# A change to a kernel

A Trainium2 kernel in raw Bass. Each change is traced through the code before it is run; then its result is given, and at the end why.

## The inputs

From the reference program:

~~~python
D_MODEL = 1024
BATCH = 1
SEQ = 256
DEPTH = 2
HEAD_DIM = 64
MEM_DIM = D_MODEL // 4
MEM_HEADS = MEM_DIM // HEAD_DIM
MEM_LEN = 256
FOX_DIM = D_MODEL - MEM_DIM
FOX_HEADS = FOX_DIM // HEAD_DIM
CONV_DIM = D_MODEL - MEM_DIM
CONV_WIDTH = 31
Q_BLOCK = 128
D_FF = ((8 * D_MODEL // 3 + 127) // 128) * 128
N_EXPERTS = 8
TOP_K = 2
EXPERT_FF = 7 * D_MODEL // 2
EXPERT_BLOCK = 128
N_FOX = (DEPTH + 1) // 2
N_CONV = DEPTH // 2
EPS = 1e-6
NEG_INF = -1e30
DEPTH_2 = 1
CHUNK = 64
N_DIFF_HEADS = 4
N_SB_HEADS = 8
DIFF_WIDTH = N_DIFF_HEADS * 2 * HEAD_DIM
SB_WIDTH = N_SB_HEADS * HEAD_DIM
MIX_WIDTH = DIFF_WIDTH + SB_WIDTH
IN_WIDTH = 3 * MIX_WIDTH
D_FF_2 = 4 * D_MODEL
ROPE_THETA = 10000.0
NORM_EPS = 1e-6
N_MOD = 6
_drawn_inputs = setup_inputs
def setup_inputs(seed=0):
    out = dict(first_inputs(seed))
    for name, value in second_inputs(seed + 1).items():
        if name != "x":
            out[name + "_2"] = value
    return out
def setup_inputs(seed=0):
    import zlib
    import numpy as np
    out = dict(_drawn_inputs(seed))
    spreads = {}
    factors = {'norm_mix': 3.631,
     'norm_mem': 8.0,
     'g_mq': 8.0,
     'g_mk': 8.0,
     'fox_g_q': 8.0,
     'fox_g_k': 7.895,
     'conv_b_in': 3.987,
     'conv_dw_b': 3.052,
     'conv_ln_g': 4.541,
     'conv_ln_b': 5.178,
     'ada_b_2': 3.416,
     'mix_norm_g_2': 8.0,
     'lambda_q1_2': 8.0,
     'lambda_k1_2': 8.0,
     'lambda_k2_2': 8.0,
     'diff_subln_g_2': 158.892,
     'ffn_norm_g_2': 18.603,
     'final_norm_g_2': 23.795}
    for name, (base, spread) in spreads.items():
        noise = np.random.default_rng([zlib.crc32(name.encode()), seed]).standard_normal(out[name].shape)
        drawn = base * np.exp(spread * noise) if base else spread * noise
        out[name] = __import__('jax').numpy.asarray(drawn.astype(out[name].dtype))
    for name, factor in factors.items():
        out[name] = (out[name] * factor).astype(out[name].dtype)
    return out
~~~

## The kernel

This version passes the check below. Parts that the changes do not touch are left out, as marked.

~~~python
from contextlib import ExitStack
import numpy as np
import concourse.bass as bass
from concourse import mybir
F32 = mybir.dt.float32
F32R = mybir.dt.float32r
I32 = mybir.dt.int32
U32 = mybir.dt.uint32
ALU = mybir.AluOpType
ACT = mybir.ActivationFunctionType
AX_X = mybir.AxisListType.X
P = 128
D = 1024
KT = D // P
T = 256
TT = T // P
# ... lines 17 to 20 left out
MEM = MEM_HEADS * HD
# ... lines 22 to 44 left out
    return max(n for n, (chunk, _) in enumerate(order) if chunk == c) + 1
# ... lines 46 to 53 left out
MAXBLK = E + EXTRA
# ... lines 55 to 62 left out
C_ID, C_HEAD, C_ONES = 0, P, 2 * P
C_EPS = 3 * P
C_ROT = C_EPS + 1
# ... lines 66 to 117 left out
FF0_CH = FF0 // T
FF2_CH = FF2 // T
# ... lines 120 to 140 left out
UNITS_A = (["mk0", "mv0", "mq0"] + [f"{w}{j}" for j in range(3) for w in ("fq", "fk", "fv")]
           + [f"fo{j}" for j in range(4)] + FF0_ORDER + ["mk1", "mv1", "mq1"] + CI_ORDER
           + [f"co{j}" for j in range(4)])
UNITS_B = ([f"{w}{j}" for j in range(2) for w in ("sq", "sk", "sv")] + [f"{w}{j}" for w in ("dk", "dq", "dv")
           for j in range(2)] + [f"wo{j}" for j in range(4)]
           + ffn_order(FF2_CH, ("a",), "b"))
UNITS = UNITS_A + UNITS_B
NUMBER = {name: n for n, name in enumerate(UNITS)}
SPLIT = [name for name in UNITS if not name.startswith("ada")]
POS = {name: p for p, name in enumerate(SPLIT)}
# ... lines 151 to 158 left out
POS0 = len([name for name in UNITS_A if name in POS])
MOE_ORDER = [(name[0], int(name[1:]), half) for name in ffn_order(MOE_CH, ("g", "u"), "d") for half in range(2)]
MOE_UNITS = len(MOE_ORDER)
ACT_TURN = MOE_ORDER.index(("d", 0, 0))
assert MOE_UNITS % RAW == 0 and MOE_UNITS % SPL == 0
MOE_USES = {6: ["T0", "T2", "T4", "T6", "G1"], 7: ["T1", "T3", "T5", "G0"]}
MOE_BANK = {use: (b, len(uses), j) for b, uses in MOE_USES.items() for j, use in enumerate(uses)}
class Sessions:
    def __init__(self):
        self.fills, self.drains, self.at = [0] * 8, [0] * 8, {}
    def add(self, name, bank, own_signal=False, own_drain=False):
        assert name not in self.at, name
        self.at[name] = (bank, self.fills[bank] + 1, self.drains[bank])
        if not own_drain:
            self.drains[bank] += 1
        if not own_signal:
            self.fills[bank] += 1
def build(nc, x_dram, mem_dram, c_dram, cst_dram, cols_dram, main_dram, moe_dram, out):
    ctx = ExitStack()
    with ctx:
# ... lines 179 to 181 left out
        def sem(name):
            if name not in sems:
                sems[name] = ctx.enter_context(nc.semaphore(name))
            return sems[name]
# ... lines 186 to 192 left out
        hT = sb("hT", [P, KT, T])
        big = sb("big", [P, 8192])
        sqz = sb("sqz", [P, 2048])
# ... lines 196 to 218 left out
        kept = sb("kept", [P, 2, TT])
# ... lines 220 to 235 left out
        def cc(at, n=P):
            return cst[:, at:at + n]
        ident, headones, ones, rot = cc(C_ID), cc(C_HEAD), cc(C_ONES), cc(C_ROT)
# ... lines 239 to 241 left out
        def view(at, a, b, base=None):
# ... lines 243 to 255 left out
        mv1 = view(6400, TT, MEM)
# ... lines 257 to 259 left out
        y_tok = big[:, 2048:3072]
# ... lines 261 to 263 left out
        y_kept = y_got[0]
        sq4 = big[:, 5888:7936]
        sel = view(5120, TT, CAP)
        scat = big[:, 5376:5376 + T]
# ... lines 268 to 293 left out
        ps = ctx.enter_context(nc.psum_tensor("ps", [P, 8, 512], F32))
# ... lines 295 to 299 left out
        S = Sessions()
# ... lines 301 to 317 left out
        def add_maps(kinds):
            first = len(maps)
# ... lines 320 to 386 left out
        S.add("mcum", 5)
        for j in range(2):
            S.add(f"gather{j}", MOE_BANK[f"G{j}"][0], own_drain=True)
        before_moe = list(S.drains)
        for j in range(4):
            S.add(f"scat{j}", (6, 7, 4, 5)[j])
        S.add("scatT", 1)
        S.add("nsum5", 0)
        S.add("nrms5", 0, own_drain=True)
        S.add("idle_mix2", 7, own_signal=True, own_drain=True)
        ROPED = ("dk0", "dk1", "dq0", "dq1")
        WIN = UNITS_B[:12]
        ROT_AT = {14: 0, 17: 1, 19: 2, 21: 3}
# ... lines 400 to 442 left out
        def bank(name):
            return ps[:, S.at[name][0], :]
        def claim(pe, name):
            b, _, k = S.at[name]
            if k:
                pe.wait_ge(sem(f"drained{b}"), k)
        def wait_filled(eng, name):
            b, k, _ = S.at[name]
            eng.wait_ge(sem(f"filled{b}"), k)
        def wait_drained(eng, name):
            b, _, k = S.at[name]
            eng.wait_ge(sem(f"drained{b}"), k + 1)
        def filled(name):
            return sem(f"filled{S.at[name][0]}")
# ... lines 457 to 462 stand in the diff
            eng.wait_ge(sem("unit_done"), past_moe(POS[name] + 1, nb))
        def wait_loaded(eng, n, nb=None):
            turns = 16 * (n // RAW + 1)
            eng.wait_ge(sem(f"ring_loaded{n % RAW}"), turns if nb is None else nb * (16 * MOE_UNITS // RAW) + turns)
        RAW_STREAM = {name: r for r, name in enumerate(
            ("mem0", "x", "ffn0", "mem1", "mix1", "ffn1", "mix2", "ffn2", "final"))}
        SPLIT_STREAM = {name: s for s, name in enumerate(("mem0", "x", "ffn0", "mem1", "mix1", "mix2", "ffn2"))}
        def wait_raw(eng, name, k=KT - 1):
            eng.wait_ge(sem("norm_raw"), KT * RAW_STREAM[name] + k + 1)
        def wait_hi(eng, name, k=KT - 1):
            eng.wait_ge(sem("norm_hi"), KT * SPLIT_STREAM[name] + k + 1)
        POOL_TILES = {"mem0": 0, "x": 0, "ffn0": 0, "mem1": KT, "mix1": 0, "mix2": 0, "ffn2": 0}
        def wait_lo(eng, name, k=None):
            before = list(POOL_TILES)[:SPLIT_STREAM[name]]
            by_pool, mine = sum(POOL_TILES[b] for b in before), POOL_TILES[name]
            if mine and (k is None or k < mine):
                eng.wait_ge(sem("norm_lo_pool"), by_pool + (mine if k is None else k + 1))
            if mine < KT and (k is None or k >= mine):
                eng.wait_ge(sem("norm_lo_dve"), KT * len(before) - by_pool + (KT if k is None else k + 1) - mine)
        block = ctx.enter_context(nc.Block())
        @block.sync
        def _(sp):
            def load(n, nb=None):
# ... lines 486 to 493 left out
                src = main_dram[n:n + 1, :, :].rearrange("a p f -> p (a f)")
                sp.dma_start(raw[:, n % RAW, :], src).then_inc(sem(f"ring_loaded{n % RAW}"), 16)
            def load_expert(j, e):
                s = (U0 + j) % RAW
                src = moe_dram[e, j:j + 1, :, :].rearrange("a b p f -> p (a b f)")
# ... lines 499 to 517 left out
            for j in range(MOE_UNITS):
                sp.wait_ge(sem("lo_ready"), POS0 + j - RAW + 1)
                load_expert(j, slice(0, 1))
                if j == 20:
                    sp.wait_ge(sem("x_scattered"), 16 * 2 * TT)
                    sp.dma_start(x_blk, x_rows[1:2, :, :].rearrange("a p f -> p (a f)")).then_inc(sem("x_loaded"), 16)
            sp.wait_ge(sem("moe_plan"), 2)
            nb = sp.value_load(nbt[0:1, 0:1], min_val=E, max_val=MAXBLK)
            last = sp.value_load(nbt[0:1, 1:2], min_val=E - 1, max_val=MAXBLK - 1)
            with sp.Fori(0, last) as i:
                e = sp.value_load(etab[0:1, bass.ds(i + 1, 1)], min_val=0, max_val=E - 1)
                for j in range(MOE_UNITS):
                    sp.wait_ge(sem("lo_ready"), i * MOE_UNITS + POS0 + MOE_UNITS + j - RAW + 1)
                    load_expert(j, bass.ds(e, 1))
                    if j == 12:
                        sp.wait_ge(sem("moe_y"), i * 2 + 3)
                        sp.dma_start(y_rows[bass.ds(i, 1), :, :].rearrange("a p f -> p (a f)"),
                                     y_tok).then_inc(sem("y_stored"), 16)
                    if j == 20:
                        b, per, use = MOE_BANK["G1"]
                        sp.wait_ge(sem(f"moe_filled{b}"), i * per + use + 1)
                        sp.dma_start(x_blk, x_rows[bass.ds(i + 2, 1), :, :].rearrange("a p f -> p (a f)")).then_inc(
# ... lines 540 to 551 stand in the diff
                pool.memset(keys[:, :, :], 0.0).then_inc(sem(name), 1)
            def subtract_hi(name, src=normed):
                for k in range(POOL_TILES[name]):
                    wait_hi(pool, name, k)
                    pool.tensor_tensor(xl[:, k, :], src[:, k, :], xh[:, k, :].bitcast(F32),
# ... lines 557 to 610 left out
            pool.memset(y_tok[:, 0:1], 0.0).then_inc(sem("moe_y"), 1)
            pool.memset(marks[:, 0:1], 0.0).then_inc(sem("y_stored"), 1)
# ... lines 613 to 631 left out
            last = pool.value_load(nbt[0:1, 1:2], min_val=E - 1, max_val=MAXBLK - 1)
            pool.wait_ge(sem("x_scattered"), 16 * 2 * TT)
            pool.wait_ge(sem("moe_kept"), 2)
            pool.wait_ge(sem("y_stored"), last * 16 + 1)
# ... lines 636 to 650 left out
                                   ALU.add).then_inc(sem("y_kept"), 1)
# ... lines 652 to 670 left out
        def _(act):
# ... lines 672 to 676 left out
            def split_hi(p, nb=None):
                n = NUMBER[SPLIT[p]]
                wait_loaded(act, n, nb)
                if p >= SPL:
                    wait_done(act, SPLIT[p - SPL], nb)
                act.activation(wh[:, p % SPL, :], raw[:, n % RAW, :], ACT.Copy).then_inc(sem("hi_ready"), 1)
            def split_after(name, nb=None):
                p = POS[name] + SPL
                if p >= len(SPLIT):
                    return
                if nb is None and p >= POS0:
                    wait_loaded(act, U0 + p - POS0)
                    wait_done(act, name)
                    act.activation(wh[:, p % SPL, :], raw[:, (U0 + p - POS0) % RAW, :],
                                   ACT.Copy).then_inc(sem("hi_ready"), 1)
                else:
                    split_hi(p, nb)
            def square(src, dst, j):
                act.activation(dst[:, 512 * j:512 * j + 512], pair_of(src, j), ACT.Square).then_inc(sem("norm_sq"), 1)
# ... lines 696 to 708 left out
            def norm_hi(name, src=normed):
                for k in range(KT):
                    wait_raw(act, name, k)
                    act.activation(xh[:, k, :], src[:, k, :], ACT.Copy).then_inc(sem("norm_hi"), 1)
            def norm_hi_shifted(name, at):
                for k in range(KT):
                    wait_raw(act, name, k)
                    act.activation(xh[:, k, :], normed[:, k, :], ACT.Identity,
                                   bias=mod[:, at + k:at + k + 1]).then_inc(sem("norm_hi"), 1)
# ... lines 718 to 814 left out
            def attention(rng, meanwhile=None, before=None):
                n, a0 = len(rng), rng[0]
                for i in range(n + PV_LAG + 1):
# ... lines 818 to 839 left out
                                       ACT.Copy).then_inc(sem("mix_hi"), 1)
                    if meanwhile:
# ... lines 842 to 855 stand in the diff
                wait_drained(act, name)
                act.activation(ah[:, c % 2, :], sg[:, c % 2, :], ACT.Copy).then_inc(sem("hid_hi"), 1)
            for name in ffn_order(FF0_CH, ("g", "u"), "d"):
# ... lines 859 to 867 left out
                if name == f"u{FF0_CH - 1}":
                    norm_hi("mem1")
            wait_lo(act, "mem1")
            warm(ACT.Sqrt)
            for j in range(4):
# ... lines 873 to 880 stand in the diff
            values_out("mv1", mv1)
# ... lines 882 to 884 left out
            def diagonals(first, last):
                for n in range(first, last):
# ... lines 887 to 962 left out
            act.wait_ge(sem("rms"), BY_TOKEN.index(4) + 1)
# ... lines 964 to 971 left out
                act.activation(four_of(xgh, j), bank(f"gather{j}"), ACT.Copy).then_inc(sem("gather_hi"), 1)
# ... lines 973 to 979 stand in the diff
                    act.wait_ge(sem("unit_done"), past(MOE_UNITS) + POS0 + j + 1)
                    act.activation(wh[:, p % SPL, :], raw[:, n % RAW, :], ACT.Copy).then_inc(sem("hi_ready"), 1)
                def turned_hi(c):
                    b, per, use = MOE_BANK[f"T{c}"]
                    act.wait_ge(sem(f"moe_filled{b}"), past(per) + use + 1)
                    act.activation(ah[:, c % 2, :], ps[:, b, :], ACT.Copy).then_inc(sem("moe_hid_hi"), 1)
                for j in range(first, end):
                    kind, c, half = MOE_ORDER[j]
                    if kind == "g" and half == 1:
                        act.wait_ge(sem("unit_done"), past(MOE_UNITS) + POS0 + j + 1)
# ... lines 990 to 996 stand in the diff
                        b, per, use = MOE_BANK[f"G{half}"]
                        act.wait_ge(sem(f"moe_filled{b}"), past(per) + use + 1)
                        act.activation(four_of(xgh, half), ps[:, b, :], ACT.Copy).then_inc(sem("gather_hi"), 1)
            def block_out(past):
                act.wait_ge(sem("y_stored"), past(16) + 1)
                for g in range(2):
                    act.activation(y_tok[:, 512 * g:512 * g + 512], ps[:, 4 + g, :],
                                   ACT.Copy).then_inc(sem("moe_y"), 1)
            block_units(0, ACT_TURN, lambda per: 0)
            with act.Fori(0, last) as i:
                warm(ACT.Silu)
                block_units(ACT_TURN, MOE_UNITS, lambda per: i * per)
# ... lines 1009 to 1015 stand in the diff
                wait_drained(act, f"scat{j}")
# ... lines 1017 to 1022 stand in the diff
                if kind == "sq":
                    wait_done(act, name, nb)
                    act.activation(pair_of(qT, 2 + j), bank(name), ACT.Copy, scale=SCALE).then_inc(drained(name), 1)
                elif kind == "sk":
                    wait_done(act, name, nb)
                    src = bank(name).rearrange("p (a b) -> p a b", a=2)
                    act.activation(kz[0:HD, 8 + 4 * j:12 + 4 * j:2, :], src[0:HD, :, :], ACT.Copy)
                    act.activation(kz[HD:P, 9 + 4 * j:12 + 4 * j:2, :], src[HD:P, :, :],
# ... lines 1031 to 1095 left out
            sub_sd(3)
            sub_hi(2)
# ... lines 1098 to 1111 stand in the diff
                if name[0] == "a":
                    hidden_hi(c, name)
            warm(ACT.Sqrt)
            for j in range(4):
                wait_drained(act, f"down2_{j}")
                square(hT, sqz, j)
            norm_sd_by_token(7)
        @block.tensor
        def _(pe):
# ... lines 1121 to 1126 left out
            def weights(name, k, nb=None):
                pe.wait_ge(sem("lo_ready"), past_moe(POS[name] + 1, nb))
                s = POS[name] % SPL
                return [w[:, s, :].rearrange("p (k n) -> p k n", k=k) for w in (wh, wl)]
            def turn(name, pieces):
                claim(pe, name)
                for at, src in pieces:
                    ins = pe.transpose(bank(name)[:, at:at + P], src, ident)
                ins.then_inc(filled(name), 1)
            def norm_sum(k, src=sqz):
                claim(pe, f"nsum{k}")
                for j in range(KT):
                    if j % 2 == 0:
# ... lines 1140 to 1157 stand in the diff
                pe.wait_ge(sem("rms"), BY_TOKEN.index(k) + 1)
                claim(pe, f"nrms{k}")
                for t in range(TT):
                    ins = pe.transpose(bank(f"nrms{k}")[:, P * t:P * t + P], rcol[:, t:t + 1].broadcast_to([P, P]), ident)
                ins.then_inc(filled(f"nrms{k}"), 1)
                if idle:
                    keep_running(idle, 12)
            def head_sum(k):
# ... lines 1166 to 1172 left out
                ins.then_inc(filled(f"qsum{k}"), 1)
# ... lines 1174 to 1182 left out
            def by_channels(name, nb=None, ready=None, half_done=None):
# ... lines 1184 to 1194 left out
                ins.then_inc(sem("unit_done"), 1)
            def arriving(stream):
                return lambda k: wait_lo(pe, stream, k)
            def by_tokens(name, nb=None, half_done=None):
                h, l = weights(name, KT, nb)
                claim(pe, name)
                for t in range(TT):
                    for k in range(KT):
                        c = slice(P * t, P * t + P)
                        ins = exact(bank(name)[:, T * t:T * t + T], (xh[:, k, c], xl[:, k, c]), (h[:, k, :], l[:, k, :]),
                                    k == 0, k == KT - 1)
                    if half_done and t == 0:
                        half_done()
                ins.then_inc(sem("unit_done"), 1)
            def by_heads(name, w, n, stream):
                claim(pe, name)
                for k in range(KT):
# ... lines 1212 to 1218 stand in the diff
                h, l = weights(name, 2, nb)
                pe.wait_ge(sem("hid_lo"), count)
                a = [t[:, c % 2, :].rearrange("p (k n) -> p k n", k=2) for t in (ah, al)]
                for o in range(KT):
                    for k in range(2):
                        n = slice(P * o, P * o + P)
# ... lines 1225 to 1230 stand in the diff
                for _ in range(n):
                    pe.transpose(bank(name)[:, 0:P], ident, ident)
            claim(pe, "idle_start")
            pe.wait_ge(sem("idle_tile"), 1)
            for _ in range(20):
                mm(bank("idle_start")[:, 0:P], idle_tile, idle_tile, start=True, stop=True)
            pe.wait_ge(sem("ld_cst"), 16)
            norm_sum(0)
# ... lines 1239 to 1243 left out
            mm(bank("lam")[:, 0:2], ones, lam[:, 0:2], start=True, stop=True).then_inc(filled("lam"), 1)
# ... lines 1245 to 1303 left out
                    ins.then_inc(sem("unit_done"), 1)
# ... lines 1305 to 1339 left out
            def attention(rng, meanwhile=None):
                n, a0 = len(rng), rng[0]
                for i in range(n + PV_LAG):
# ... lines 1343 to 1356 left out
                    if 0 <= i - PV_LAG < n:
# ... lines 1358 to 1365 left out
                        last = m["kind"] != "diff" or a % 2 == 1
                        mm(o[:, 0:T], m["v"][0], pT[:, 0:T], start=not second, stop=False, skip_group_check=True)
                        if m["kind"] == "mem":
                            ins = mm(o[:, 0:T], m["v"][1], pT[:, T:2 * T], start=False, stop=last,
                                     skip_group_check=True)
                        else:
                            ins = mm(o[:, P:T], m["v"][1], pT[:, T:T + P], start=False, stop=last,
                                     skip_group_check=True)
# ... lines 1374 to 1377 left out
            for name in ffn_order(FF0_CH, ("g", "u"), "d"):
                c = int(name[1:])
                if name[0] == "d":
# ... lines 1381 to 1389 stand in the diff
                by_channels(name)
# ... lines 1391 to 1395 left out
            def convolve(first, last):
                for n in range(first, last):
# ... lines 1398 to 1407 left out
            def co_part(name, k0, outs, rows=None):
                h, l = weights(name, 2)
                first, last = name == "co0", name == "co3"
# ... lines 1411 to 1419 left out
            def lnvar(cs):
                for c in cs:
                    pe.wait_ge(sem("ln_sq"), c + 1)
                    ins = mm(bank("lnvar")[:, 0:T], ones, sqz[:, T * c:T * c + T], start=(c == 0), stop=(c == CT - 1),
                             skip_group_check=True)
# ... lines 1425 to 1451 left out
                ins.then_inc(sem("unit_done"), 1)
# ... lines 1453 to 1455 left out
                pe.wait_ge(sem("norm_sq"), 4 * k + j + 1)
# ... lines 1457 to 1460 left out
            def router_pair(j):
# ... lines 1462 to 1465 left out
                for k in (2 * j, 2 * j + 1):
                    ins = mm(bank("router")[0:E, 0:T], router_w[:, k, :], hT[:, k, :], start=(k == 0), stop=(k == KT - 1),
                             skip_group_check=True)
# ... lines 1469 to 1493 left out
            mm(b[:, 2 * E:3 * E], ones, M[:, E:2 * E], start=False, stop=True,
               skip_group_check=True).then_inc(filled("mcum"), 1)
            def gather(psum, j):
                for c in range(4):
                    for t in range(TT):
                        ins = mm(psum[:, CAP * c:CAP * c + CAP], z_tok[:, t, P * (4 * j + c):P * (4 * j + c) + P],
# ... lines 1500 to 1504 left out
            for j in range(2):
                claim(pe, f"gather{j}")
                gather(bank(f"gather{j}"), j).then_inc(filled(f"gather{j}"), 1)
            pe.wait_ge(sem("moe_plan"), 2)
            nb = pe.value_load(nbt[0:1, 0:1], min_val=E, max_val=MAXBLK)
            def tokens_of_earlier_blocks(psum, j):
                for c in range(2):
# ... lines 1512 to 1519 stand in the diff
                    ins = mm(psum[:, T * c:T * c + T], y_tok[:, P * o:P * o + P], scat, start=False, stop=True,
                             skip_group_check=True)
                return ins
            for b in (0, 1, 2, 3, 6, 7):
                pe.wait_ge(sem(f"drained{b}"), before_moe[b])
            with pe.Fori(0, nb) as i:
                def unit(j, k):
                    p = POS0 + j
                    pe.wait_ge(sem("lo_ready"), i * MOE_UNITS + p + 1)
                    return [w[:, p % SPL, :].rearrange("p (k n) -> p k n", k=k) for w in (wh, wl)]
                def spare(use):
                    b, per, at = MOE_BANK[use]
                    pe.wait_ge(sem(f"moe_drained{b}"), i * per + at + 1)
                    return ps[:, b, :], sem(f"moe_filled{b}")
                def spare_drained(use):
                    b, per, at = MOE_BANK[use]
                    pe.wait_ge(sem(f"moe_drained{b}"), i * per + at + 2)
                def turned(c):
                    pe.wait_ge(sem("moe_prod"), i * MOE_CH + c + 1)
                    psum, done = spare(f"T{c}")
# ... lines 1540 to 1542 left out
                def next_rows(g):
                    psum, done = spare(f"G{g}")
# ... lines 1545 to 1548 left out
                for j, (kind, c, half) in enumerate(MOE_ORDER):
# ... lines 1550 to 1564 left out
                                pe.wait_ge(sem("moe_y"), i * 2 + 1)
# ... lines 1566 to 1574 left out
                    ins.then_inc(sem("unit_done"), 1)
                    if (kind, half) == ("g", 1) and c >= 1:
                        turned(c - 1)
                    if (kind, c) == ("d", MOE_CH - 2):
                        if half == 0:
                            turned(MOE_CH - 1)
                            pe.wait_ge(sem("x_loaded"), i * 16 + 16)
                        next_rows(half)
            for b in (6, 7):
                pe.wait_ge(sem(f"moe_drained{b}"), nb * len(MOE_USES[b]) + 1)
            pe.wait_ge(sem("last_sel"), 1)
            turn("scatT", [(P * t, last_sel[:, t, :]) for t in range(TT)])
            pe.wait_ge(sem("y_kept"), TT)
            for j in range(4):
                if j == 2:
                    pe.wait_ge(sem("moe_y"), nb * 2 + 1)
                claim(pe, f"scat{j}")
                tokens_of_earlier_blocks(bank(f"scat{j}"), j)
            wait_drained(pe, "scatT")
            for j in range(4):
                scatter(bank(f"scat{j}"), j).then_inc(filled(f"scat{j}"), 1)
            norm_sum_by_token(5, "idle_mix2")
            def sb_scores(g):
                for name in (f"sq{g // 2}", f"sk{g // 2}"):
                    wait_drained(pe, name)
                for i in pair(g):
                    s, k, q = bank(f"sbs{i}"), kz[:, 8 + i, :], qT[:, 4 + i // 2, :]
                    claim(pe, f"sbs{i}")
                    mm(s[:, 0:T], k[:, 0:P], q, start=True, stop=True)
                    mm(s[:, T:T + P], k[:, P:T], q[:, P:T], start=True, stop=True).then_inc(filled(f"sbs{i}"), 1)
            def sb_suffix(g):
                for i in pair(g):
# ... lines 1607 to 1611 left out
                    mm(x[:, T:T + P], sufx, m[:, T:T + P], start=True, stop=True,
                       skip_group_check=True).then_inc(filled(f"sbx{i}"), 1)
            def sb_out(g):
                wait_drained(pe, f"sv{g // 2}")
                claim(pe, f"sbo{g}")
                for i in pair(g):
# ... lines 1618 to 1621 left out
                    mm(o[:, P:T], v[1], sb_a[:, i % 2, T:T + P], start=False, stop=True,
                       skip_group_check=True).then_inc(sem("sb_pv"), 1)
# ... lines 1624 to 1693 left out
            wo_part("wo2", SB_ROWS, (1,), first=True)
            sub_spread(3)
            for name in ("wo0", "wo1", "wo2"):
                wo_part(name, DIFF_ROWS).then_inc(sem("unit_done"), 1)
            wo_part("wo3", (*SB_ROWS, *DIFF_ROWS), first=True).then_inc(sem("unit_done"), 1)
            norm_sum_by_token(6, "idle_ffn2")
# ... lines 1700 to 1706 stand in the diff
        @block.vector
        def _(dve):
# ... lines 1709 to 1720 left out
            def split_lo(p, nb=None):
                n = NUMBER[SPLIT[p]]
                dve.wait_ge(sem("hi_ready"), past_moe(p + 1, nb))
                rest(wl[:, p % SPL, :], raw[:, n % RAW, :], wh[:, p % SPL, :]).then_inc(sem("lo_ready"), 1)
            def split_after(name, nb=None):
                p = POS[name] + SPL
                if p >= len(SPLIT):
                    return
                if nb is None and p >= POS0:
                    dve.wait_ge(sem("hi_ready"), p + 1)
                    rest(wl[:, p % SPL, :], raw[:, (U0 + p - POS0) % RAW, :],
                         wh[:, p % SPL, :]).then_inc(sem("lo_ready"), 1)
                else:
                    split_lo(p, nb)
# ... lines 1735 to 1886 left out
            def attention(rng, meanwhile=None, beside=None):
                n, a0 = len(rng), rng[0]
                for i in range(n + PV_LAG + 1):
# ... lines 1890 to 1918 left out
                    if 0 <= i - PV_LAG - 1 < n and (i - PV_LAG - 1) % 2 == 1:
# ... lines 1920 to 1924 left out
                        else:
                            dve.wait_ge(sem("mix_hi"), g + 1)
# ... lines 1927 to 1941 stand in the diff
            def modulation(j):
# ... lines 1943 to 1951 left out
            for name in ffn_order(FF0_CH, ("g", "u"), "d"):
# ... lines 1953 to 1958 left out
                n = NUMBER[SPLIT[POS[name] + SPL]] + 1
                while UNITS[n] not in POS:
                    modulation(int(UNITS[n][3:]))
                    n += 1
                if name == "g1":
                    dve.wait_ge(sem("ld_mem1"), 16)
                    wait_lo(dve, "ffn0")
                    norm_raw(mem1, gains(V_MEM + 8), rn_mem[:, :])
# ... lines 1967 to 1972 stand in the diff
            link(V.tensor_tensor(mod[:, :], mod[:, :], cols[:, V_ADA:V_ADA + 48], ALU.add))
# ... lines 1974 to 2117 left out
            V.tensor_scalar(klast[:, :, :], kcol[:, :, :], pexp[:, 9:10], None, ALU.subtract).then_inc(sem("moe_last"), 1)
            for j in range(2):
# ... lines 2120 to 2126 stand in the diff
            V.tensor_copy(yidx[:, :, :], kfl[:, :, :]).then_inc(sem("moe_kept"), 1)
            dve.wait_ge(sem("moe_plan"), 2)
            nb = dve.value_load(nbt[0:1, 0:1], min_val=E, max_val=MAXBLK)
            with dve.Fori(0, nb) as i:
                def split_next(j):
                    n, p = U0 + j + SPL, POS0 + j + SPL
                    dve.wait_ge(sem("hi_ready"), i * MOE_UNITS + p + 1)
                    rest(wl[:, p % SPL, :], raw[:, n % RAW, :], wh[:, p % SPL, :]).then_inc(sem("lo_ready"), 1)
                def turned_lo(c):
# ... lines 2136 to 2141 stand in the diff
                        dve.wait_ge(sem("moe_silu"), i * MOE_CH + c + 1)
                        V.tensor_tensor(sg[:, c % 2, :], sg[:, c % 2, :], ps[:, 2 * (c % 2) + 1, :],
# ... lines 2144 to 2150 stand in the diff
                        b = MOE_BANK[f"G{half}"][0]
                        dve.wait_ge(sem("gather_hi"), i * 2 + 2 + half + 1)
                        rest(four_of(xgl, half), ps[:, b, :], four_of(xgh, half)).then_inc(sem(f"moe_drained{b}"), 1)
            wait_filled(dve, "scatT")
            V.tensor_copy(scat, bank("scatT")[:, 0:T]).then_inc(drained("scatT"), 1)
# ... lines 2156 to 2164 stand in the diff
            def rope(r):
                j = r % 2
# ... lines 2167 to 2274 left out
            def gated_residual(name, j, at):
                for t in range(2):
                    o = 2 * j + t
# ... lines 2278 to 2288 stand in the diff
            for name in ffn_order(FF2_CH, ("a",), "b"):
                c = int(name[1:])
                if name[0] == "a":
                    wait_done(dve, name, nb)
                    if c >= 2:
                        dve.wait_ge(sem("hid_lo"), FF0_CH + c - 1)
# ... lines 2295 to 2303 stand in the diff
def units_by_columns(w):
    return w.reshape(KT, P, -1, T).transpose(2, 1, 0, 3).reshape(-1, P, UW)
def units_by_rows(w):
    return w.reshape(-1, 2, P, D).transpose(0, 2, 1, 3).reshape(-1, P, UW)
def main_units(A):
    fox, kv, win = A["fox_w_in"][0], A["w_mem_kv"], A["w_in_2"][0]
    by_name = {}
    def put(prefixes, units):
        per = len(units) // len(prefixes)
# ... lines 2313 to 2336 left out
    for j, (kind, c, half) in enumerate(MOE_ORDER):
# ... lines 2338 to 2350 left out
    for at, name in ((V_MIX, "norm_mix"), (V_MEM, "norm_mem"), (V_FFN, "norm_ffn"), (V_CB, "conv_b_in"),
                     (V_DWB, "conv_dw_b"), (V_LNG, "conv_ln_g"), (V_LNB, "conv_ln_b"), (V_MIX2, "mix_norm_g_2"),
                     (V_FFN2, "ffn_norm_g_2"), (V_FIN2, "final_norm_g_2"), (V_SUB, "diff_subln_g_2"),
                     (V_ADA, "ada_b_2"), (V_TAP, "conv_dw")):
        put(at, A[name])
    for at, name in ((V_FGQ, "fox_g_q"), (V_FGK, "fox_g_k"), (V_GMQ, "g_mq"), (V_GMK, "g_mk")):
# ... lines 2357 to 2382 left out
~~~

## The check

Each version is built for the chip and then run in the instruction-level simulator with its race detector on. The run must end, and the outputs must be finite and agree with the reference within bounds. A version can fail by a data race, a semaphore race, a deadlock, NaN or inf, wrong values, a read of memory that it has not written, or a refusal by the build. The simulator fills memory that was never written with NaN and refuses most reads of bytes that still belong to an earlier tile.

## Change 1, to the kernel above

~~~diff
--- before.py
+++ after.py
@@ -457,6 +457,14 @@
         def drained(name):
             return sem(f"drained{S.at[name][0]}")
         BY_TOKEN = (2, 4, 5, 6, 7)
+        SQ_ADDS = [(2, 1), (2, 2), (3, 1), (3, 2), (3, 3), (5, 1), (6, 1), (6, 2), (7, 1)]
+        SUM_PAIRS = {2: (0, 3), 5: (2, 0, 3), 6: (0, 3), 7: (0, 2, 3)}
+        def squares_in(eng, k, j):
+            added = [n for n, (norm, _) in enumerate(SQ_ADDS) if norm == k]
+            if j == 0 and added:
+                eng.wait_ge(sem("sq_added"), added[-1] + 1)
+            else:
+                eng.wait_ge(sem("norm_sq"), 4 * k + j + 1)
         def past_moe(count, nb):
             return count if nb is None else nb * MOE_UNITS + count
         def wait_done(eng, name, nb=None):
@@ -540,12 +548,10 @@
                             sem("x_loaded"), 16)
             for n in range(U0, len(UNITS)):
                 load(n, nb)
-            for half in range(2):
-                k = KT // 2 * half
-                wait_raw(sp, "final", k + KT // 2 - 1)
-                sp.dma_start(out[:, T * k:T * (k + KT // 2)],
-                             sqz[:, T * k:T * (k + KT // 2)]).then_inc(sem("stored"), 16)
-            sp.wait_ge(sem("stored"), 32)
+            for k in range(0, KT, 2):
+                wait_raw(sp, "final", k + 1)
+                sp.dma_start(out[:, T * k:T * (k + 2)], sqz[:, T * k:T * (k + 2)]).then_inc(sem("stored"), 16)
+            sp.wait_ge(sem("stored"), 16 * KT // 2)
         @block.gpsimd
         def _(pool):
             def zero_keys(keys, name):
@@ -842,14 +848,16 @@
                         meanwhile(i)
             split_after("fo0")
             warm(ACT.Sqrt)
-            for j in range(4):
+            split_after("fo1")
+            for j in range(3):
                 wait_drained(act, f"fo{j}")
                 square(hT, sqz, j)
-                if 0 < j < 3:
-                    split_after(f"fo{j}")
+            split_after("fo2")
+            wait_drained(act, "fo3")
+            square(hT, sqz, 3)
             norm_sd_by_token(2)
+            norm_hi("ffn0")
             split_after("fo3")
-            norm_hi("ffn0")
             act.wait_ge(sem("ld_c"), 16)
             act.activation(c_row, c_row, ACT.Silu).then_inc(sem("c_ready"), 1)
             def hidden_hi(c, name):
@@ -873,8 +881,8 @@
                 wait_drained(act, f"down0_{j}")
                 square(hT, sqz, j)
             qk_square(8)
+            split_after("mk1")
             norm_sd(3, rn)
-            split_after("mk1")
             wait_done(act, "mv1")
             norm_hi("mix1")
             split_after("mv1")
@@ -973,7 +981,7 @@
             act.wait_ge(sem("moe_plan"), 2)
             nb = act.value_load(nbt[0:1, 0:1], min_val=E, max_val=MAXBLK)
             last = act.value_load(nbt[0:1, 1:2], min_val=E - 1, max_val=MAXBLK - 1)
-            def block_units(first, end, past):
+            def block_units(first, end, past, beyond=True):
                 def split_next(j):
                     n, p = U0 + j + SPL, POS0 + j + SPL
                     act.wait_ge(sem(f"ring_loaded{n % RAW}"), past(16 * MOE_UNITS // RAW) + 16 * (n // RAW + 1))
@@ -990,7 +998,8 @@
                         act.activation(sg[:, c % 2, :], ps[:, 2 * (c % 2), :], ACT.Silu).then_inc(sem("moe_silu"), 1)
                     if (kind, c, half) == ("d", MOE_CH - 2, 0):
                         turned_hi(MOE_CH - 1)
-                    split_next(j)
+                    if beyond or j < MOE_UNITS - 1:
+                        split_next(j)
                     if kind == "g" and half == 1 and c >= 1:
                         turned_hi(c - 1)
                     if (kind, c) == ("d", MOE_CH - 2):
@@ -1009,7 +1018,7 @@
                 block_units(0, 3, lambda per: i * per + per)
                 block_out(lambda per: i * per)
                 block_units(3, ACT_TURN, lambda per: i * per + per)
-            block_units(ACT_TURN, MOE_UNITS, lambda per: last * per)
+            block_units(ACT_TURN, MOE_UNITS, lambda per: last * per, beyond=False)
             block_out(lambda per: last * per)
             warm(ACT.Sqrt)
             for j in range(4):
@@ -1017,6 +1026,7 @@
                 square(hT, sqz, j)
             norm_sd_by_token(5)
             norm_hi_shifted("mix2", 0)
+            split_hi(POS[UNITS_B[2]], nb)
             act.wait_ge(sem("keys_zeroed"), 2)
             def taken(name):
                 kind, j = name[:2], int(name[2])
@@ -1098,14 +1108,19 @@
             sub_hi(3)
             wait_done(act, "wo0", nb)
             split_after("wo0", nb)
-            for j in range(4):
+            wait_drained(act, "wo0")
+            square(hT, sqz, 0)
+            wait_done(act, "wo1", nb)
+            split_after("wo1", nb)
+            for j in (1, 2):
                 wait_drained(act, f"wo{j}")
                 square(hT, sqz, j)
-                if 0 < j < 3:
-                    split_after(f"wo{j}", nb)
+            split_after("wo2", nb)
+            wait_drained(act, "wo3")
+            square(hT, sqz, 3)
             norm_sd_by_token(6)
+            norm_hi_shifted("ffn2", 24)
             split_after("wo3", nb)
-            norm_hi_shifted("ffn2", 24)
             for name in ffn_order(FF2_CH, ("a",), "b"):
                 c = int(name[1:])
                 split_after(name, nb)
@@ -1140,18 +1155,19 @@
                         pe.wait_ge(sem("norm_sq"), 4 * k + j // 2 + 1)
                     ins = mm(bank(f"nsum{k}")[:, 0:T], ones, src[:, T * j:T * j + T], start=(j == 0), stop=(j == KT - 1))
                 ins.then_inc(filled(f"nsum{k}"), 1)
-            def add_by_token(k, c, src):
+            def add_by_token(k, c, src, first=0, last=KT - 1):
                 for t in range(TT):
                     at = T * c + P * t
-                    ins = mm(bank(f"nsum{k}")[:, t:t + 1], src[:, at:at + P], ones[:, 0:1], start=(c == 0 and t == 0),
-                             stop=(c == KT - 1), skip_group_check=True)
+                    ins = mm(bank(f"nsum{k}")[:, t:t + 1], src[:, at:at + P], ones[:, 0:1], start=(c == first and t == 0),
+                             stop=(c == last), skip_group_check=True)
                 return ins
             def norm_sum_by_token(k, idle):
                 claim(pe, f"nsum{k}")
-                for c in range(KT):
-                    if c % 2 == 0:
-                        pe.wait_ge(sem("norm_sq"), 4 * k + c // 2 + 1)
-                    ins = add_by_token(k, c, sqz)
+                pairs = SUM_PAIRS[k]
+                for j in pairs:
+                    squares_in(pe, k, j)
+                    for c in (2 * j, 2 * j + 1):
+                        ins = add_by_token(k, c, sqz, 2 * pairs[0], 2 * pairs[-1] + 1)
                 ins.then_inc(filled(f"nsum{k}"), 1)
                 if idle:
                     keep_running(idle, 2)
@@ -1212,7 +1228,7 @@
                     wait_raw(pe, stream, k)
                     ins = mm(bank(name)[0:n, 0:T], w[:, k, :], normed[:, k, :], start=(k == 0), stop=(k == KT - 1))
                 ins.then_inc(filled(name), 1)
-            def down(name, acc, c, last, count, nb=None):
+            def down(name, acc, c, last, count, nb=None, pair_done=None):
                 if c == 0:
                     for j in range(4):
                         claim(pe, f"{acc}{j}")
@@ -1225,6 +1241,8 @@
                         ins = exact(bank(f"{acc}{o // 2}")[:, T * (o % 2):T * (o % 2) + T], (h[:, k, n], l[:, k, n]),
                                     (a[0][:, k, :], a[1][:, k, :]), c == 0 and k == 0 and o % 2 == 0,
                                     c == last and k == 1, skip_group_check=True)
+                    if pair_done and o in (1, 3, 5):
+                        ins.then_inc(sem(pair_done), 1)
                 ins.then_inc(sem("unit_done"), 1)
             def keep_running(name, n):
                 claim(pe, name)
@@ -1381,9 +1399,14 @@
                     down(name, "down0_", c, FF0_CH - 1, c + 1)
                 else:
                     by_channels(name, ready=arriving("ffn0") if name == "g0" else None)
+            def norm_sum_of_added(k):
+                claim(pe, f"nsum{k}")
+                squares_in(pe, k, 0)
+                for c in range(2):
+                    ins = mm(bank(f"nsum{k}")[:, 0:T], ones, sqz[:, T * c:T * c + T], start=(c == 0), stop=(c == 1))
+                ins.then_inc(filled(f"nsum{k}"), 1)
             by_channels("mk1", ready=arriving("mem1"))
-            norm_sum(3)
-            by_tokens("mv1")
+            by_tokens("mv1", half_done=lambda: norm_sum_of_added(3))
             head_sum(8)
             by_channels("mq1", ready=arriving("mix1"))
             for name in CI_ORDER:
@@ -1512,8 +1535,7 @@
                     o = 2 * j + c
                     for t in range(TT):
                         at = T * c + P * t
-                        mm(psum[:, at:at + P], y_kept[:, t, P * o:P * o + P], ident, start=(c == 0 and t == 0), stop=False,
-                           skip_group_check=True)
+                        pe.transpose(psum[:, at:at + P], y_kept[:, t, P * o:P * o + P], ident)
             def scatter(psum, j):
                 for c in range(2):
                     o = 2 * j + c
@@ -1700,7 +1722,7 @@
             for name in ffn_order(FF2_CH, ("a",), "b"):
                 c = int(name[1:])
                 if name[0] == "b":
-                    down(name, "down2_", c, FF2_CH - 1, FF0_CH + c + 1, nb)
+                    down(name, "down2_", c, FF2_CH - 1, FF0_CH + c + 1, nb, "last_pair" if c == FF2_CH - 1 else None)
                 else:
                     by_channels(name, nb, arriving("ffn2") if name == "a0" else None)
             norm_sum_by_token(7, None)
@@ -1927,15 +1949,25 @@
                             rest(xl[:, to, :], o, xh[:, to, :]).then_inc(drained(f"pv{g}"), 1)
                     if meanwhile:
                         meanwhile(i)
+            def add_squares(k, j):
+                n = SQ_ADDS.index((k, j))
+                dve.wait_ge(sem("norm_sq"), 4 * k + j + 1)
+                if j > 1:
+                    dve.wait_ge(sem("sq_added"), n)
+                V.tensor_tensor(sqz[:, 0:512], sqz[:, 0:512], sqz[:, 512 * j:512 * j + 512],
+                                ALU.add).then_inc(sem("sq_added"), 1)
             def residual(name, j):
                 h2 = pair_of(hT, j)
                 V.tensor_tensor(h2, h2, bank(name), ALU.add).then_inc(drained(name), 1)
             split_after("fo0")
-            for j in range(4):
+            for j in range(3):
                 wait_done(dve, f"fo{j}")
                 residual(f"fo{j}", j)
-                if j == 1:
-                    split_after("fo1")
+            split_after("fo1")
+            add_squares(2, 1)
+            add_squares(2, 2)
+            wait_done(dve, "fo3")
+            residual("fo3", 3)
             split_after("fo2")
             norm_split("ffn0", hT, gains(V_FFN), norm_rms_by_token(2))
             split_after("fo3")
@@ -1967,6 +1999,8 @@
             for j in range(4):
                 wait_done(dve, f"d{FF0_CH - 1}")
                 residual(f"down0_{j}", j)
+            for j in (1, 2, 3):
+                add_squares(3, j)
             norm_rms(3, rn)
             norm_split("mix1", hT, gains(V_MIX + 8), rn[:, :])
             dve.wait_ge(sem("ada_done"), ADA_UNITS)
@@ -2120,7 +2154,6 @@
                 dve.wait_ge(sem("gather_hi"), j + 1)
                 rest(four_of(xgl, j), bank(f"gather{j}"),
                      four_of(xgh, j)).then_inc(sem(f"moe_drained{MOE_BANK[f'G{j}'][0]}"), 1)
-            split_after("co3")
             link(V.tensor_scalar(kept[:, :, :], kcol[:, :, :], pexp[:, 9:10], None, ALU.is_lt))
             V.tensor_tensor(gkept[:, :, :], gcol[:, :, :], kept[:, :, :], ALU.mult).then_inc(sem("moe_kept"), 1)
             link(V.tensor_tensor(kfl[:, :, :], kcol[:, :, :], kept[:, :, :], ALU.mult))
@@ -2136,6 +2169,7 @@
                     b = MOE_BANK[f"T{c}"][0]
                     dve.wait_ge(sem("moe_hid_hi"), i * MOE_CH + c + 1)
                     rest(al[:, c % 2, :], ps[:, b, :], ah[:, c % 2, :]).then_inc(sem(f"moe_drained{b}"), 1)
+                split_next(-1)
                 for j, (kind, c, half) in enumerate(MOE_ORDER):
                     if (kind, half) == ("u", 1):
                         dve.wait_ge(sem("unit_done"), i * MOE_UNITS + POS0 + j + 1)
@@ -2144,7 +2178,8 @@
                                         ALU.mult).then_inc(sem("moe_prod"), 1)
                     if (kind, c, half) == ("d", MOE_CH - 2, 0):
                         turned_lo(MOE_CH - 1)
-                    split_next(j)
+                    if j < MOE_UNITS - 1:
+                        split_next(j)
                     if (kind, half) == ("g", 1) and c >= 1:
                         turned_lo(c - 1)
                     if (kind, c) == ("d", MOE_CH - 2):
@@ -2156,9 +2191,11 @@
             for j in range(4):
                 wait_filled(dve, f"scat{j}")
                 residual(f"scat{j}", j)
+            add_squares(5, 1)
             root = norm_rms_by_token(5)
             dve.wait_ge(sem("gs_ready"), 1)
             norm_shifted("mix2", gs[:, 0, :], root, 0)
+            split_lo(POS[UNITS_B[2]], nb)
             cos2 = cc(C_COS, T).unsqueeze(1).broadcast_to([P, 2, T])
             sin2 = cc(C_SIN, T).unsqueeze(1).broadcast_to([P, 2, T])
             dve.wait_ge(sem("keys_zeroed"), 2)
@@ -2278,11 +2315,16 @@
                     ins = stt(hT[:, o, :], bank(name)[:, T * t:T * t + T], mod[:, at + o:at + o + 1], hT[:, o, :],
                               ALU.mult, ALU.add)
                 ins.then_inc(drained(name), 1)
-            for j in range(4):
+            for j in range(3):
                 wait_done(dve, f"wo{j}", nb)
                 gated_residual(f"wo{j}", j, 16)
-                if j < 2:
-                    split_after(f"wo{j}", nb)
+                if j == 0:
+                    split_after("wo0", nb)
+            split_after("wo1", nb)
+            add_squares(6, 1)
+            add_squares(6, 2)
+            wait_done(dve, "wo3", nb)
+            gated_residual("wo3", 3, 16)
             split_after("wo2", nb)
             norm_shifted("ffn2", gs[:, 1, :], norm_rms_by_token(6), 24)
             split_after("wo3", nb)
@@ -2295,9 +2337,12 @@
                     link(V.tensor_scalar(sg[:, c % 2, :], bank(name), 0.0, None, ALU.max))
                     V.tensor_tensor(sg[:, c % 2, :], sg[:, c % 2, :], bank(name), ALU.mult).then_inc(drained(name), 1)
                 split_after(name, nb)
-            for j in range(4):
-                wait_done(dve, f"b{FF2_CH - 1}", nb)
+            for j in range(3):
+                dve.wait_ge(sem("last_pair"), j + 1)
                 gated_residual(f"down2_{j}", j, 40)
+            add_squares(7, 1)
+            wait_done(dve, f"b{FF2_CH - 1}", nb)
+            gated_residual("down2_3", 3, 40)
             norm_raw(hT, gains(V_FIN2), norm_rms_by_token(7))
 def rope_count(j):
     return 2 * min(j, 2) + max(0, j - 2)
~~~

### Trace

1. Hunks in order.
 - Helpers `SQ_ADDS`, `SUM_PAIRS`, `squares_in`: new semaphore `sq_added`.
 - SP: final store becomes four DMAs from `sqz` on `stored`.
 - ACT fo part: splits move around the squares; `norm_hi("ffn0")` comes before `split_after("fo3")`.
 - ACT: `split_after("mk1")` comes before `norm_sd(3)`.
 - ACT `block_units`: `beyond`; the last block skips its last split, and `split_hi(POS[UNITS_B[2]], nb)` follows `mix2`.
 - ACT wo part: same moves as fo.
 - PE: `add_by_token` gains `first`/`last`, and the norm sum walks `SUM_PAIRS`.
 - PE `down`: increments `last_pair`. Norm 3 is summed inside `mv1`.
 - PE `tokens_of_earlier_blocks`: identity `mm` becomes `pe.transpose`, banks 6, 7, 4, 5.
 - DVE: `add_squares`, reordered residuals, `split_after("co3")` replaced by `split_next(-1)`, `split_lo` after `mix2`, `last_pair` waits.

2. Counts of `sq_added`. The entries have indices 0..8. DVE calls them in the order (2,1), (2,2), (3,1), (3,2), (3,3), (5,1), (6,1), (6,2), (7,1), matching the list. `squares_in(pe, k, 0)` waits for 2, 5, 6, 8, 9 for norms 2, 3, 5, 6, 7. The accumulate (2,2) reads what (2,1) wrote on the same engine; it waits for `n` = 1, which (2,1) supplies. (3,2) waits for 3, (3,3) for 4, (6,2) for 7. Each is met exactly by the preceding add. Those waits close the same-engine hazard.

3. Coverage of sums. Norm 2: pair 0 holds 0+1+2, pair 3 is separate. Norm 5: pair 0 holds 0+1; pairs 2 and 3 are separate. Norm 6 is as norm 2, norm 7 as norm 5. Norm 3: all in pair 0, summed as c = 0, 1. For norm 5, `first` = 4 and `last` = 7, with pair order 2, 0, 3: the start is at c = 4, t = 0. Column t = 1 then finds a clear bit and overwrites, and later c values accumulate. Nothing is missing or doubled.

4. Can ACT overwrite squares early? The PE reads pair 0 only after `sq_added`, and `filled(nsum)` follows the PE reads. The root chain that releases the next residual follows that fill, so DVE's reads and writes of `sqz` are ordered before the next printed squares.

5. fo part, deadlock question. `UNITS_B[2]` being the unit formerly split by `split_next(MOE_UNITS - 1)` gives SPL = 3. `fo3` is therefore split by `split_after("fo0")`, still first on both engines. ACT's `split_after("fo1")` waits for `fo1` on the PE, which needs no square. DVE waits `norm_sq` 10 and 11 after draining fo0..fo2, and ACT's three squares need only those drains. Then `fo3` is drained and squared. `norm_hi("ffn0")` waits `norm_raw`, which DVE writes after `wait_done fo3`, so `xh` is no longer in use. The wo part runs alike: wo3's split is at `wo0`. Closed.

6. mk1/mv1. `mv1` is split three units earlier, in the ffn loop, so its first half needs neither `norm_sd(3)` nor `split_after("mk1")`. The PE issues `nsum3` after t = 0, and DVE's adds wait only on the four squares and on earlier adds. The banks of `nsum3` and `mv1` stand in left-out lines; a shared bank cannot be shown. The second half starts its own group with `k == 0`, after the first half is complete.

7. MoE splits. For `split_next(-1)`: p = POS0+2, n = U0+2. At i = 0 DVE waits `hi_ready` POS0+3, and the raw slot is (U0+2)%RAW, the same as the removed `split_after("co3")`. At i = 1 the wait is MOE_UNITS+POS0+3, supplied by ACT's j = MOE_UNITS-1 in the turn of block 0, where `beyond` is True. The last block's DVE iteration ends at j = MOE_UNITS-2, as does ACT's with `beyond=False`. Then `split_hi`/`split_lo` take unit POS0+2, `split_lo` with the wait `nb * MOE_UNITS + POS0 + 3`. Count and order agree. Writing `wl` is safe, as `hi_ready` follows ACT's `unit_done` wait. SP's earlier loads need lower `lo_ready` values; no cycle appears.

8. `last_pair`: on the final `b` unit the last product of o = 1, 3, 5 increments it, giving 1, 2, 3. DVE reads bank `down2_j` at j+1, while the PE has gone on to another accumulator. Trainium's TensorE page says matmuls complete in program order, so the pair is finished. `down2_3` uses `unit_done`. No PSUM conflict. ACT squares 0 and 1 follow the drains, so `add_squares(7, 1)` (norm_sq 30) ends.

9. Final store: k = 0, 2, 4, 6; each waits two tiles more and writes 512 columns, 2048 in all. The final wait is 16*8//2 = 64 = 4*16. Closed.

10. `tokens_of_earlier_blocks`. Before: `mm(..., start=(c == 0 and t == 0), stop=False, skip_group_check=True)`, one start per bank, columns 0, 128, 256, 384. `scatter` follows on the same bank with `start=False`: `mm(psum[:, T * c:T * c + T], y_tok..., scat, start=False, stop=True`. It must add to the kept rows. Now: `pe.transpose(psum[:, at:at + P], y_kept[...], ident)`, with no start argument, four times per bank. Does the bank still carry all its bits at `scatter`?

11. A transpose is a matmul instruction whose result must replace old data, and `turn` relies on that: several transposes into one bank, no clearing before. To overwrite a column left set by earlier units, each must therefore act as a starting matmul. The Trainium skill's PSUM page says such a matmul clears the bits over the whole 2 KiB bank for the quadrants written and then sets only its own columns; it calls packed transposes safe because nothing accumulates there. Here something does accumulate.

12. By hand for scat0, bank 6. Transpose at 0 sets bits 0:128. Transpose at 128 clears the bank and sets 128:256. Transpose at 256 leaves 256:384. Transpose at 384 leaves only 384:512. Scatter c = 0 writes 0:256 with start off: bits clear, so it overwrites, and the kept rows of both token halves are lost for channel tile 0. Scatter c = 1 writes 256:512: 256:384 is overwritten, 384:512 is added. Banks 7, 4, 5 behave alike. Three quarters of the earlier blocks' expert output never reaches `hT` through `residual(f"scat{j}", j)`.

13. Could it be harmless? `y_kept` holds the weighted sums from all blocks but the last, so with at least E = 8 blocks it is most of the MoE result. The lost values are finite and no error is raised. The remaining doubt is the default flag inside the builder's transpose: if it did not touch bits, stale set bits could rescue the sum.

14. Forecast: semaphores, splits and square sums close, apart from the unseen banks of step 6. The fault met is the PSUM start flag on repeated transposes before an accumulating scatter, giving finite but wrong output.

Verdict before the run: it gives wrong values (chance of passing: 27 in 100).

### Result

The version failed with a data race.

~~~text
PsumBankConflict: PSUM bank conflict (core 0): Activation READ(ps) and the earlier PE WRITE(ps) both use PSUM bank 4, partitions 0-31, and nothing orders them: the earlier instruction is PE instruction #7765 and engine Activation is only synchronized with PE instructions through #7756.
Prior Instruction I-7955 :  PE Matmult out=[dt.float32@ps_set+2048:[[4096, 128], [1, 512]]] in=[dt.float32r@wh_set+3072:[[6144, 128], [1, 512]], dt.float32r@al_set+384:[[1024, 128], [1, 128]]] start_tensor_calc=False stop_tensor_calc=True tile_size=(128, 128) tile_position=(0, 0) 
Current Instruction I-2695 : ACT Activation wait:S[y_stored]>=R[Activation_tmp_2692] out=[dt.float32@big_set+2048:[[8192, 128], [1, 512]]] in=[dt.float32@ps_set+2048:[[4096, 128], [1, 512]], 0, 1, 0] func=ActivationFunctionType.Copy  update:S[moe_y]++1
~~~

## Trying a fix

The message pairs ACT instruction I-2695, the Copy of `ps[:, 4 + g, :]` at g = 0 into `big` + 2048 (`y_tok`), with PE #7765, a product from `al` into bank 4 with stop set, likely in the block's last `d` unit. ACT is synchronized only through #7756. Before the change `split_next(MOE_UNITS - 1)` waited for `unit_done` `past(MOE_UNITS) + POS0 + MOE_UNITS`, which also guarded `block_out`. Change 1's `if beyond or j < MOE_UNITS - 1:` drops it for the last block; the remaining split waits end one unit lower, and `y_stored` orders only the store. The repair must restore that count before `block_out`, without the early split. Inside `Fori`, the next block's `block_units(0, 3, ...)` already waits for higher counts, so only the last call needs it. DVE's skipped split guarded no such read.

~~~diff
--- before.py
+++ after.py
@@ -1020,4 +1020,5 @@
                 block_units(3, ACT_TURN, lambda per: i * per + per)
             block_units(ACT_TURN, MOE_UNITS, lambda per: last * per, beyond=False)
+            act.wait_ge(sem("unit_done"), last * MOE_UNITS + POS0 + MOE_UNITS)
             block_out(lambda per: last * per)
             warm(ACT.Sqrt)
~~~

The new wait counts every unit through the last one of block `last`, so both reads of banks 4 and 5 follow the final products. The PE reaches that count without waiting for `block_out`, so no deadlock is added. The delayed split keeps its later place. The main risk is the one in steps 10 to 13: if `pe.transpose` clears the bank's written bits, wrong values now show at `scat`. The unseen banks of step 6 weigh less. Chance of passing: 52 in 100.

The patched version gave wrong values.

~~~text
output 0 (1, 256, 1024): relative error 4.197e-01 (under 2e-2 is asked for); farthest at (0, 66, 307): 53.8004035949707 for -129.57362365722656
~~~

### A second try, on top of the first

The first try's cause held: the bank 4 conflict is gone, and the run now ends with wrong values that the race had hidden, relative error 4.197e-01 against 2e-2. The deciding steps are 10 to 12. `tokens_of_earlier_blocks` puts four transposes into each `scat` bank, and `scatter` then adds with `start=False`. The Trainium skill's PSUM page says that a starting matmul clears the written bits of the whole bank. With a start on each transpose, bits survive only in columns 384 to 511, so `scatter` overwrites columns 0 to 383: three quarters of the `y_kept` sums are lost. The repair needs one start per bank, at `c == 0 and t == 0`. The printed `pe.transpose` calls pass no start flag, so the identity `mm` returns here alone. In `turn`, `nrms` and `keep_running` nothing printed accumulates onto transposes.

~~~diff
--- before.py
+++ after.py
@@ -1537,5 +1537,6 @@
                     for t in range(TT):
                         at = T * c + P * t
-                        pe.transpose(psum[:, at:at + P], y_kept[:, t, P * o:P * o + P], ident)
+                        mm(psum[:, at:at + P], y_kept[:, t, P * o:P * o + P], ident, start=(c == 0 and t == 0), stop=False,
+                           skip_group_check=True)
             def scatter(psum, j):
                 for c in range(2):
~~~

The first product clears the bank's bits once, the other three overwrite their clear columns, and all four set bits, so `scatter` adds over 512 columns as in the passing version. Operands, banks and semaphores stay the same. No race appeared in the last run, so the rest of the change likely orders its accesses. What remains is a second source of wrong values, such as a square sum or a bank shared by `nsum3` and `mv1`. Chance of passing: 88 in 100.

The patched version passed the check.

The run confirms both repairs: the wait alone removed the conflict, and restoring the identity `mm` alone turned wrong values into a pass. It was not run on a chip. It cures both faults and adds no more order than needed. It gives up the hunk of `tokens_of_earlier_blocks`; the skipped last split and all other hunks stay. Of those, the runs prove none singly. The passing run shows no further fault.

## Why change 1 failed

The deciding rule is that two engines on one bank and quadrant must be ordered; it is in the message and in the Trainium skill's PSUM page. Before the change the wait inside the final `split_next` protected `block_out`. That page reports collisions as error 1004 with wrong reads. ACT could also copy an unfinished sum, so a chip would be harmed too (not run).

The second fault rests on the same page's rule for written bits: a starting write clears them over the whole bank, and a later write without a start adds only where they are set. One start per bank, on the first identity product, protected the kept rows before the change.

The trace in hindsight. Step 7 went wrong. It closed on "The last block's DVE iteration ends at j = MOE_UNITS-2, as does ACT's with `beyond=False`", checking only split counts, slots, loads and the safety of writing `wl`. It assumed the skipped call did nothing but prepare a weight. The body of `split_next`, with its `unit_done` wait, and `block_out`, whose only wait is `y_stored`, are both printed. Laid side by side they show banks 4 and 5 read with the last unit unawaited. Step 14's "semaphores ... close" inherits the error. It also names the PSUM start flag as the fault met, and the verdict says wrong values; the unordered read of bank 4 was met first.

Steps 10 to 12 hold as a second fault. Step 11 inferred the clearing from `turn`, since the flag of `pe.transpose` is not printed, and step 13 left the builder's default as a doubt. The runs rule out a rescue by stale bits: with the wait in place the values were wrong, and the patched version, which differs only in the identity `mm`, passed. They do not show which columns lost their bits, so the clearing by each transpose stays an inference.

To carry over. When a change skips the last call of a helper, list the waits inside that helper and check whether the next instruction on that engine relied on one, here a PSUM read that needed the final `unit_done`. A fault found elsewhere in the same change does not close that check, since either one may be met first.
